# A change to a kernel

A Trainium2 kernel in Tile. Each change is traced through the code before it is run; then its result is given, and at the end why.

## The inputs

From the reference program:

~~~python
D_MODEL = 1024
BATCH = 1
SEQ = 512
DEPTH = 2
HEAD_DIM = 64
NSA_HEADS = 8
NSA_KV_GROUPS = 2
NSA_HPG = NSA_HEADS // NSA_KV_GROUPS
CMP_LEN = 32
CMP_STRIDE = 16
CMP_HIDDEN = 256
SEL_BLOCK = 64
SEL_TOPK = 16
WINDOW = 512
NSA_QBLOCK = 64
FORCE_BONUS = 1e4
GLA_HEADS = 4
GLA_DK = 32
GLA_DV = 64
GLA_RANK = 16
GLA_TAU = 16.0
GLA_CHUNK = 64
SG_GROUPS = 4
SG_CH = 64
SG_CHUNK = 128
NSA_W = NSA_HEADS * HEAD_DIM
GLA_W = GLA_HEADS * GLA_DV
SG_W = SG_GROUPS * SG_CH
D_MIX = NSA_W + GLA_W + SG_W
KV_W = NSA_KV_GROUPS * HEAD_DIM
IN_SIZES = (NSA_W, KV_W, KV_W, KV_W, KV_W, KV_W, KV_W, NSA_HEADS * 3,
            GLA_HEADS * GLA_DK, GLA_HEADS * GLA_DK, GLA_W, GLA_RANK, GLA_W, 2 * SG_W)
D_IN = sum(IN_SIZES)
D_FF = -(-8 * D_MODEL // (3 * 256)) * 256
ROPE_THETA = 10000.0
NORM_EPS = 1e-6
kernel_name = "hybrid_nsa_gla_gmlp_trunk"
_drawn_inputs = setup_inputs
def setup_inputs(seed: int = 0) -> dict:
    key = jax.random.key(seed)
    ks = jax.random.split(key, 32)
    L = DEPTH
    res = (2.0 * DEPTH) ** -0.5
    def nrm(k, shape, scale):
        return jax.random.normal(k, shape, jnp.float32) * scale
    def gain(k, shape):
        return 1.0 + nrm(k, shape, 0.02)
    return {
        "x": nrm(ks[0], (BATCH, SEQ, D_MODEL), 1.0),
        "attn_norm": gain(ks[1], (L, D_MODEL)),
        "w_in": nrm(ks[2], (L, D_MODEL, D_IN), D_MODEL ** -0.5),
        "cmp_pos_k": nrm(ks[3], (L, CMP_LEN, HEAD_DIM), 0.1),
        "cmp_w1_k": nrm(ks[4], (L, CMP_LEN * HEAD_DIM, CMP_HIDDEN), (CMP_LEN * HEAD_DIM) ** -0.5),
        "cmp_w2_k": nrm(ks[5], (L, CMP_HIDDEN, HEAD_DIM), CMP_HIDDEN ** -0.5),
        "cmp_pos_v": nrm(ks[6], (L, CMP_LEN, HEAD_DIM), 0.1),
        "cmp_w1_v": nrm(ks[7], (L, CMP_LEN * HEAD_DIM, CMP_HIDDEN), (CMP_LEN * HEAD_DIM) ** -0.5),
        "cmp_w2_v": nrm(ks[8], (L, CMP_HIDDEN, HEAD_DIM), CMP_HIDDEN ** -0.5),
        "gla_w_up": nrm(ks[9], (L, GLA_RANK, GLA_HEADS * GLA_DK), GLA_RANK ** -0.5),
        "gla_b_up": nrm(ks[10], (L, GLA_HEADS * GLA_DK), 0.1),
        "gla_norm": gain(ks[11], (L, GLA_DV)),
        "sg_ln_g": gain(ks[12], (L, SG_W)),
        "sg_ln_b": nrm(ks[13], (L, SG_W), 0.02),
        "sg_w": nrm(ks[14], (L, SG_GROUPS, SG_CHUNK, SG_CHUNK), SG_CHUNK ** -0.5),
        "sg_b": 1.0 + nrm(ks[15], (L, SG_GROUPS, SG_CHUNK), 0.1),
        "w_out": nrm(ks[16], (L, D_MIX, D_MODEL), D_MIX ** -0.5 * res),
        "ffn_norm": gain(ks[17], (L, D_MODEL)),
        "w_gate": nrm(ks[18], (L, D_MODEL, D_FF), D_MODEL ** -0.5),
        "w_up": nrm(ks[19], (L, D_MODEL, D_FF), D_MODEL ** -0.5),
        "w_down": nrm(ks[20], (L, D_FF, D_MODEL), D_FF ** -0.5 * res),
        "final_norm": gain(ks[21], (D_MODEL,)),
    }
def setup_inputs(seed=0):
    import zlib
    import numpy as np
    out = dict(_drawn_inputs(seed))
    spreads = {}
    factors = {'attn_norm': 4.717,
     'cmp_pos_k': 8.0,
     'cmp_pos_v': 12.782,
     'gla_b_up': 5.962,
     'gla_norm': 8.0,
     'sg_ln_g': 8.0,
     'sg_ln_b': 8.0,
     'ffn_norm': 4.949,
     'final_norm': 7.546}
    for name, (base, spread) in spreads.items():
        noise = np.random.default_rng([zlib.crc32(name.encode()), seed]).standard_normal(out[name].shape)
        drawn = base * np.exp(spread * noise) if base else spread * noise
        out[name] = __import__('jax').numpy.asarray(drawn.astype(out[name].dtype))
    for name, factor in factors.items():
        out[name] = (out[name] * factor).astype(out[name].dtype)
    return out
~~~

## The kernel

This version passes the check below. Parts that the changes do not touch are left out, as marked.

~~~python
import math
from contextlib import ExitStack
import numpy as np
import concourse.bass as bass
import concourse.tile as tile
from concourse import mybir
from concourse._compat import with_exitstack
F32 = mybir.dt.float32
F32R = mybir.dt.float32r
BF16 = mybir.dt.bfloat16
I32 = mybir.dt.int32
U8 = mybir.dt.uint8
AF = mybir.ActivationFunctionType
ALU = mybir.AluOpType
AX = mybir.AxisListType
P = 128
SEQ = 512
D = 1024
L = 2
KT = D // P
NT = SEQ // P
DFF = 2816
NF = DFF // P
H = 8
G = 2
HD = 64
NC_ = 31
GH = 4
DK = 32
DV = 64
EPS = 1e-6
NEG = -1e30
WPRI = 400
WU = (5, 2, 1)
EPRI = 600
EP = {}
JS = 3
XPOOL = (1,)
WPOOL = {}
WSITE = {}
XKP = ()
SORD = (3, 2, 1, 0)
TT = "tttt"
ATAGS = "gggggggg"
OT = "o"
P0B = (3, 3, 2, 2)
PREP = {(0, 0): (("q", 0), ("q", 1)), (0, 1): (("c", 0),), (0, 3): (("d", 0),), (1, 0): (("q", 2),), (2, 0): (("q", 3),), (2, 3): (("c", 1),),
        (4, 0): (("d", 1),)}
NBOTH = 2
ISP = (3, 1, 0)
ISA = (2,)
PBK = {"g": 2, "s": 3, "t": 2, "o": 1}
JG = ((0,), (1,), (2, 3))
BTAGS = "ggsssgto"
# ... lines 55 to 60 stand in the diff
def shape_constants():
    half = HD // 2
    inv = (1.0 / (np.float32(10000.0) ** (np.arange(half, dtype=np.float32) / np.float32(half)))).astype(np.float32)
    def rope_tab(pos):
        ang = (pos.astype(np.float32)[:, None] * inv[None, :]).astype(np.float32).astype(np.float64)
        c, s = np.cos(ang), np.sin(ang)
        return np.concatenate([c, c, -s, s], axis=1).astype(np.float32)
    tok = rope_tab(np.arange(SEQ)).reshape(NT, P, 2, HD).transpose(1, 2, 0, 3)
    rope = np.ascontiguousarray(tok).reshape(P, 2 * NT * HD)
    cend = np.arange(NC_) * 16 + 31
    ct = rope_tab(np.concatenate([cend, cend]))
    ropec = np.zeros((P, 2 * HD), np.float32)
    ropec[: 2 * NC_] = ct
    j = np.arange(P)
    i = np.arange(P)
    tsel = np.zeros((P, 9, P), np.float32)
    lmask = np.zeros((P, 7, 64), np.float32)
    for l, s in enumerate(LEVELS):
        for t in range(P):
            b = t // (2 * s) * (2 * s)
            m = b + s
            if t >= m:
                tsel[m : t + 1, l, t] = 1
            else:
                tsel[t + 1 : m, l, t] = 1
        up = np.array([b * 2 * s + s + r for b in range(P // (2 * s)) for r in range(s)])
        ub = up // (2 * s)
        lmask[:, l, :] = ((j[:, None] // (2 * s) == ub[None, :]) & (j[:, None] % (2 * s) < s)).astype(np.float32)
    tsel[:, 7, :] = j[:, None] > i[None, :]
    tsel[:, 8, :] = j[:, None] <= i[None, :]
    eye8 = np.eye(P, dtype=np.float32)
    masks8 = np.concatenate([lmask.reshape(P, 448), eye8], axis=1)
    t = np.arange(SEQ).reshape(NT, P)
    cm = np.zeros((P, NT, 32), np.float32)
    for n in range(NT):
        bad = (np.concatenate([cend, [10 ** 6]])[None, :] > t[n][:, None])
        cm[:, n, :] = np.where(bad, NEG, 0.0)
    mb = np.concatenate([np.eye(P), cm.reshape(P, -1)], axis=1).astype(np.float32)
    hones = np.zeros((P, GH), np.float32)
    for h in range(GH):
        hones[h * DK : (h + 1) * DK, h] = 1
    triu = (j[:, None] <= i[None, :]).astype(np.float32)
    fold = np.zeros((2, 64, 2 * NC_), np.float32)
    r31 = np.arange(NC_)
    fold[0, 0, :] = 1
    fold[0, 1 + r31, r31] = 1
    fold[0, 33 + r31, NC_ + r31] = 1
    fold[1, r31, r31] = 1
    fold[1, 32 + r31, NC_ + r31] = 1
    fold[1, 63, :] = 1
    fold = np.repeat(fold, 2, axis=1).transpose(1, 0, 2)
    cf = np.concatenate([rope, ropec, triu, hones,
                         np.ones((P, 1), np.float32), fold.reshape(P, -1)], axis=1).astype(np.float32)
    r64 = np.arange(64)
    am = np.zeros((64, SEQ), np.float32)
    am[:] = np.tile(np.where(i[None, :] < 2 * r64[:, None], MHI, np.where(i[None, :] == 2 * r64[:, None], 1.0, 0.0)), (1, NT))
    bb = np.zeros((64, P), np.float32)
    bb[r64, 2 * r64] = -MBIG / MHI
    bb[r64, 2 * r64 + 1] = -MBIG
    bm = np.zeros((64, 7, P), np.float32)
    for c in MDIAG:
        bm[:, c, :] = bb
    return {"am": am, "bm": bm.reshape(64, 7 * P), "eye": np.eye(P, dtype=np.float32), "cf": cf, "tsel": tsel.reshape(P, -1), "cm": np.concatenate([masks8, mb], axis=1).astype(np.float32)}
class K:
    pass
@with_exitstack
def trunk_kernel(ctx: ExitStack, tc: tile.TileContext, a, out):
    nc = tc.nc
    sq_d = 1.0 / D
    cp = ctx.enter_context(tc.tile_pool(name="cp", bufs=1))
    wp = ctx.enter_context(tc.tile_pool(name="wp", bufs=1))
    kp = ctx.enter_context(tc.tile_pool(name="kp", bufs=1))
    sm = ctx.enter_context(tc.tile_pool(name="sm", bufs=1))
    pp = ctx.enter_context(tc.tile_pool(name="pp", bufs=1, space=bass.MemoryType.PSUM))
    uid = [0]
    def nm(s):
        uid[0] += 1
        return f"{s}_{uid[0]}"
    PB = PBK
    banks = pp.tile([P, 8, 512], F32, name="banks")
# ... lines 141 to 145 left out
    def small(n, tag, bufs=4, dt=F32):
        return sm.tile([P, n], dt, tag=tag, name=nm(tag), bufs=bufs)
    sm.tile([P, 32], F32, name="pad_sm")
    ident = cp.tile([P, P], F32, name="ident")
# ... lines 150 to 173 left out
        cmr = wp.tile([P, 1024], F32, tag="raw", name="cmr", bufs=3)
# ... lines 175 to 188 left out
    q.dma_start(ident, a["eye"])
# ... lines 190 to 195 left out
    gtr = nc.tensor.transpose(gps0[:, 0:16], ga_raw, ident[0:16, 0:16])
# ... lines 197 to 200 left out
    def load_vectors():
# ... lines 202 to 209 left out
        nc.tensor.transpose(vps[:, 0:P], raw0[:, 0:P], ident)
# ... lines 211 to 221 left out
    xT = cp.tile([P, KT, SEQ], F32, name="xT")
# ... lines 223 to 247 left out
    def kt_tile():
        return kp.tile([P, 2, 2, SEQ], F32R, tag="kt", name=nm("kt"), bufs=6)
# ... lines 250 to 262 left out
            raw = wp.tile([P, 1024], F32, tag="raw", name=nm("raw"), bufs=3)
        loads(raw)
        return w_split(n, raw, pri, hl)
    def w_split(n, raw, pri=WPRI, hl=None):
        if hl is None:
            hl = wp.tile([P, 2, 1024], F32R, tag="hl", name=nm("hl"), bufs=4)
# ... lines 269 to 278 left out
        hl = w_unit(nk * w, loads, pri, raw, hl)
# ... lines 280 to 286 left out
    class Norm:
        def __init__(self):
            self.acc = sm.tile([P, SEQ], F32, tag="nacc", name=nm("nacc"), bufs=1)
            self.n = 0
        def add(self, src):
            if self.n == 0:
                nc.scalar.activation(self.acc, src, AF.Square)
            else:
                s = sm.tile([P, SEQ], F32, tag="nsq", name=nm("nsq"), bufs=1)
# ... lines 296 to 307 left out
        def broadcast(self):
            ps = psum("t")
            for t in range(NT):
                nc.tensor.transpose(ps[:, t * P : (t + 1) * P], self.r[:, t : t + 1].to_broadcast([P, P]), ident)
            rb = sm.tile([P, SEQ], F32, tag="rb", name=nm("rb"), bufs=1)
# ... lines 313 to 325 left out
    with tc.tile_pool(name="x0", bufs=1, reuse_waits="tile") as xp:
# ... lines 327 to 339 left out
        first = x_pair(0, 0, 256)
        er = []
        def e_load(q, k0):
            raw = xp.tile([P, D], F32, name=nm("er"))
            er.append((k0, 2, raw))
# ... lines 345 to 348 left out
        held = e_load(nc.sync, 2)
        tc.add_manual_dep(held.ins, first.ins.name, mybir.DependencyInfo(mybir.DependencyClass.Sync, mybir.DependencyReason.DATA),
                          reason="first loads alone")
        with tc.issue_after(held.ins):
# ... lines 353 to 358 left out
        def turn(n, m0, tag):
            ps = psum(tag)
            for m in range(2):
                for t in range(2):
                    nc.tensor.transpose(ps[:, (2 * m + t) * P : (2 * m + t + 1) * P], xs_[n][:, t, (m0 + m) * P : (m0 + m + 1) * P], ident)
            tk = slice(2 * n * P, (2 * n + 2) * P)
            hls = [[xkt[m0 // 2][:, m, s_, tk] for s_ in range(2)] for m in range(2)]
# ... lines 366 to 371 left out
            def keep():
                (nc.vector.tensor_copy if n else nc.scalar.copy)(xT[:, m0 : m0 + 2, tk], ps.rearrange("p (m t) -> p m t", m=2))
            return keep
        def weights(n):
            k0, nk, raw = er[n]
            hl = wp.tile([P, 2, 1024], F32R, tag="hl", name=nm("hl"), bufs=4)
# ... lines 378 to 381 left out
            eu.append((hl.rearrange("p s (k c) -> p s k c", k=2), k0, nk))
            return last
        pw = [psum("g") for _ in range(2)]
        with tc.issue_after(gtr.ins):
            keeps = [turn(0, 0, "s")]
        with tc.issue_after(his[0].ins):
            last = weights(0)
        for n in range(4):
            for p, q in ((0, 0), (1, 0), (0, 1)):
                for kk in range(2):
                    for t in range(2):
                        ins = nc.tensor.matmul(pw[t], xkt[n][:, kk, p, t * P : t * P + P], eu[n][0][:, q, kk, :],
                                               start=n == 0 and p + q + kk == 0, stop=n == 3 and q == 1 and kk == 1)
                with tc.issue_after(ins.ins):
                    if p + q == 0:
                        if n < 3:
                            keeps.append(turn(0, 2 * n + 2, "sst"[n]))
                            last = weights(n + 1)
                        else:
                            with tc.issue_after(los[0].ins):
                                sumsq(0)
                                sumsq(1)
                            keeps.append(turn(1, 0, "s"))
                    elif n == 3:
                        keeps.append(turn(1, 2 if p else 4, "os"[q]))
                        with tc.issue_after(his[0].ins):
# ... lines 408 to 410 left out
        with tc.issue_after(ins.ins):
            keeps.append(turn(1, 6, "s"))
# ... lines 413 to 424 left out
    class Ops:
        def __init__(self, gcols, kts, fp):
# ... lines 427 to 429 left out
            self.t = {5: kt_tile(), 6: kt_tile(), 7: fp.tile([P, 2, 2, SEQ], F32R, name=nm("op7"))}
        def at(self, i, kt, s_):
            if i in self.t:
                c = kt % 2 * 256
                return self.t[i][:, kt // 2, s_, c : c + 256]
            c = 256 if i in (3, 4) else 0
            return self.kts[(2 if i in (2, 4) else 0) + kt // 2][:, kt % 2, s_, c : c + 256]
        def need(self, i):
# ... lines 438 to 441 left out
            for kt in range(4):
# ... lines 443 to 446 left out
                a_, s_ = self.a[:, kt, :], self.s[:, kt, :]
                if i == 5:
                    nc.scalar.activation(a_, x21, AF.Copy, scale=g0)
                    stt(s_, x22, g1, a_, op0=ALU.mult, op1=ALU.subtract)
                    split_psum(hi, lo, s_)
                elif i == 6:
                    stt(s_, x11, g0, s_, op0=ALU.mult, op1=ALU.add)
                    turned(hi, lo, s_)
# ... lines 455 to 457 left out
                elif i == 0:
                    stt(s_, x12, g1, s_, op0=ALU.mult, op1=ALU.subtract)
                else:
                    turned(hi, lo, s_)
    def o_transposed(src, kt):
        for kk in range(2):
            ps = psum("t")
            for t in range(NT):
                nc.tensor.transpose(ps[:, t * P : (t + 1) * P], src[:, t, kk * P : (kk + 1) * P], ident)
            split_psum(kt[:, kk, 0, :], kt[:, kk, 1, :], ps)
    def mixer(l, norm, xkt, eu=None):
# ... lines 469 to 515 left out
        def units(c0, w, nks):
            us, k0 = [], 0
            for nk in nks:
                us.append((w_rows(w_in, k0 * P, nk, c0, w), k0, nk))
                k0 += nk
            return us
        with tc.tile_pool(name=f"mx{l}", bufs=1, reuse_waits="tile") as mp:
            def tmp(n=SEQ, dt=F32):
                return mp.tile([P, SEQ], dt, tag="tmp", name=nm("tmp"), bufs=6)[:, 0:n]
# ... lines 525 to 533 left out
            with tc.tile_pool(name=f"ma{l}", bufs=1, reuse_waits="tile") as ap:
                uv = ap.tile([P, NT, SEQ], F32, name=nm("uv"))
# ... lines 536 to 550 left out
                for g in range(4):
                    nc.tensor.transpose(wps[:, g * P : (g + 1) * P], wraw[:, g * P : (g + 1) * P], ident)
# ... lines 553 to 611 left out
                    raw = wp.tile([P, 1024], F32, tag="raw", name=nm("raw"), bufs=3)
# ... lines 613 to 626 left out
                def compressed(w_i):
# ... lines 628 to 642 left out
                    if w_i == 0:
# ... lines 644 to 655 left out
                        nc.tensor.transpose(kps[:, 0:62], kcd[0:62].rearrange("p a d -> p (a d)"), ident[0:62, 0:62])
# ... lines 657 to 697 left out
                def c1_units():
                    us, k0 = [], 0
                    for nk in (3, 3, 2):
# ... lines 701 to 706 left out
                        us.append((hl[:, :, 0 : nk * 296].rearrange("p s (k c) -> p s k c", k=nk), k0, nk))
# ... lines 708 to 711 left out
                def turn_ga(t):
                    nc.tensor.transpose(gps[0:17, t * P : (t + 1) * P], gas[t], ident)
# ... lines 714 to 734 left out
                ghl = [mp.tile([P, SEQ], F32R, tag="qr", name=nm("ghl"), bufs=4) for _ in range(2)]
                split_psum(ghl[0], ghl[1], gd)
                qkT = [mp.tile([P, SEQ], F32, tag="qr", name=nm("gqk"), bufs=4) for _ in range(2)]
# ... lines 738 to 769 left out
            with tc.tile_pool(name=f"mg{l}", bufs=1, reuse_waits="tile") as gp:
# ... lines 771 to 793 left out
                for n in range(2):
                    ats.append(gp.tile([P, GH, P], F32, name=nm("at")))
# ... lines 796 to 798 left out
                def logits(t, groups):
                    E = Es.get(t)
                    if E is None:
                        E = Es[t] = gp.tile([P, 9, P], F32, tag="E", name=nm("E"), bufs=2)
                    for n in groups:
# ... lines 804 to 807 left out
                        ins = nc.scalar.activation(E[:, c0:c1, :].rearrange("p l i -> p (l i)"), ps, AF.Exp, scale=1.0 / 16)
                    return ins
                def factors(t):
                    E = Es[t]
# ... lines 812 to 824 left out
                def diagonal(t):
                    for h in range(GH):
                        nc.scalar.activation(ats[t % 2][:, h, :], ident, AF.Copy, scale=diag[:, t, h : h + 1])
                def pick(t):
# ... lines 829 to 831 left out
                    for lv in reversed(range(2, 7)):
# ... lines 833 to 837 left out
                        ins = nc.vector.copy_predicated(av, mv, ps.rearrange("p h (b s) -> p h b s", s=s))
                    return ins
# ... lines 840 to 850 left out
                def carry(t):
                    E = Es[t]
                    kps = banks[:, 7, 0:P]
                    nc.tensor.transpose(kps, E[:, 7, :], ident)
# ... lines 855 to 866 left out
                with tc.issue_after(logits(0, (0, 1)).ins):
                    diagonal(0)
                factors(0)
                for t in range(NT):
# ... lines 871 to 886 left out
                    if t < NT - 1:
                        with tc.issue_after(picked.ins):
# ... lines 889 to 903 left out
            with tc.tile_pool(name=f"mt{l}", bufs=1, reuse_waits="tile") as tp_:
                km2 = [tp_.tile([P, 2, SEQ], F32R, name=nm("km2")) for _ in range(G)]
                km1 = [tp_.tile([P, 2, 7, P], F32R, name=nm("km1")) for _ in range(G)]
                qm1 = [tp_.tile([P, SEQ], F32R, name=nm("qm1")) for _ in range(GH)]
# ... lines 908 to 911 left out
                def prep_k(g, b):
                    kd = tmp()
                    c = (b * G + g) * HD
                    nc.vector.tensor_copy(kd.rearrange("p (t r d) -> p t r d", t=NT, r=2),
                                          kr[:, :, c : c + HD].unsqueeze(2).to_broadcast([P, NT, 2, HD]))
                    ps = psum("t")
                    for t in range(NT):
                        nc.tensor.transpose(ps[:, t * P : (t + 1) * P], kd[:, t * P : (t + 1) * P], ident)
                    hi = km2[g][64:128, b, :]
                    nc.scalar.copy(hi, ps[64:128, :])
                    nc.vector.tensor_tensor(km2[g][0:64, b, :], ps[64:128, :], hi.bitcast(F32), op=ALU.subtract)
                for g in range(G):
                    for b in range(2):
                        prep_k(g, b)
                    hi = km2[g][64:128].rearrange("p b (n c) -> p b n c", c=P)
# ... lines 927 to 932 left out
                def ev_q(t, ps):
                    q3 = ps.rearrange("p (h d) -> p h d", h=H)
                    rc = rq[:, t : t + 1]
                    t1 = mp.tile([P, SEQ], F32, tag="qr", name=nm("qr"), bufs=4)
                    t2 = tmp()
                    a1 = t1.rearrange("p (h d) -> p h d", h=H)
                    a2 = t2.rearrange("p (h d) -> p h d", h=H)
                    nc.vector.scalar_tensor_tensor(a1, q3, rc, cosb[:, t, :].unsqueeze(1).to_broadcast([P, H, 64]),
                                                   op0=ALU.mult, op1=ALU.mult)
                    nc.vector.scalar_tensor_tensor(a2[:, :, 0:32], q3[:, :, 32:64], rc,
                                                   sinb[:, t, 0:32].unsqueeze(1).to_broadcast([P, H, 32]),
                                                   op0=ALU.mult, op1=ALU.mult)
                    nc.vector.scalar_tensor_tensor(a2[:, :, 32:64], q3[:, :, 0:32], rc,
                                                   sinb[:, t, 32:64].unsqueeze(1).to_broadcast([P, H, 32]),
                                                   op0=ALU.mult, op1=ALU.mult)
                    (nc.vector if t == NT - 1 else nc.gpsimd).tensor_tensor(t1, t1, t2, op=ALU.add)
                    qrs.append(t1)
                site("q")
                proj_tok(units(C_Q, 512, (2, 2, 2, 2)), 512, ev_q, inside=lambda: o_transposed(osb, okt[2]))
                qst = [kp.tile([P, GH, SEQ], F32R, tag="kt", name=nm("qst"), bufs=6) for _ in range(G)]
                def prep_q(hp):
                    ps = psum("t")
                    for t in range(NT):
                        nc.tensor.transpose(ps[:, t * P : (t + 1) * P], qrs[t][:, hp * P : (hp + 1) * P], ident)
                    for hh in range(2):
                        hs = slice(64 * hh, 64 * hh + 64)
                        h = 2 * hp + hh
                        q_ = qst[h // GH][:, h % GH, :]
                        nc.scalar.copy(q_[0:64], ps[hs, :])
                        nc.vector.tensor_tensor(q_[64:128], ps[hs, :], q_[0:64].bitcast(F32), op=ALU.subtract)
                pcT, pcs = {}, {}
                def prep_c(g):
                    pc = tmp()
                    pc3 = pc.rearrange("p (a c) -> p a c", c=32)
                    for i2 in range(2):
                        cs = psum("s")
                        cv = cs.rearrange("p (a s c) -> p a s c", s=2, c=32)
                        for a_ in range(8):
                            i, h4 = 2 * i2 + a_ // 4, a_ % 4
                            qs = qst[g][:, h4, i * P : (i + 1) * P]
                            nc.tensor.matmul(cv[:, a_], qs, kcst[:, :, g, :], start=a_ == 0, stop=False, skip_group_check=True)
                        for b_ in range(2):
                            nc.tensor.matmul(cv[:, 4 * b_ : 4 * b_ + 4, 0, :], identb,
                                             cmask[:, 2 * i2 + b_, :].unsqueeze(1).to_broadcast([P, 4, 32]),
                                             start=False, stop=b_ == 1, skip_group_check=True)
                        pv = pc3[:, 8 * i2 : 8 * i2 + 8, :]
                        nc.scalar.copy(pv, cv[:, :, 0, :])
                        nc.vector.tensor_tensor(pv, pv, cv[:, :, 1, :], op=ALU.add)
                    nmx = small(16, "cnm", 2)
                    nc.vector.tensor_reduce(nmx, pc3, axis=AX.X, op=ALU.max)
                    nc.vector.tensor_scalar(nmx, nmx, -1e29, None, op0=ALU.max)
                    nc.vector.tensor_tensor(pc3, pc3, nmx.unsqueeze(2).to_broadcast([P, 16, 32]), op=ALU.subtract)
                    nc.scalar.activation(pc, pc, AF.Exp)
                    cd = small(16, "cd", 2)
                    nc.vector.tensor_reduce(cd, pc3, axis=AX.X, op=ALU.add)
                    nc.vector.tensor_scalar(cd, cd, 0.5, None, op0=ALU.max)
                    nc.vector.reciprocal(cd, cd)
                    gvw = gates.rearrange("p t (h b) -> p t h b", b=3)[:, :, g * GH : (g + 1) * GH, 0]
                    nc.vector.tensor_tensor(cd.rearrange("p (t h) -> p t h", t=NT), cd.rearrange("p (t h) -> p t h", t=NT),
                                            gvw, op=ALU.mult)
                    nc.vector.tensor_tensor(pc3, pc3, cd.unsqueeze(2).to_broadcast([P, 16, 32]), op=ALU.mult)
                    pcs[g] = pc
                def prep_d(g):
                    ps = psum("t")
                    for i in range(NT):
                        nc.tensor.transpose(ps[:, i * P : (i + 1) * P], pcs[g][:, i * P : (i + 1) * P], ident)
                    if g == 0:
                        pt = tp_.tile([P, 2, SEQ], F32R, name=nm("pcT"))
                        pt = [pt[:, 0, :], pt[:, 1, :]]
                    else:
                        pt = [mp.tile([P, SEQ], F32R, tag="qr", name=nm("pcT"), bufs=4) for _ in range(2)]
                    split_psum(pt[0], pt[1], ps)
                    pcT[g] = pt
                def prep(h, at):
                    for f, i in PREP.get((h, at), ()):
                        if f == "q":
                            prep_q(i)
                        elif f == "c":
                            prep_c(i)
                        else:
# ... lines 1013 to 1018 stand in the diff
                    kt = okt[hp // 2]
                    oc = tmp()
                    for hh in range(2):
                        h = 2 * hp + hh
                        g, h4 = h // GH, h % GH
                        prep(h, 0)
                        qa = qm1[h % GH]
                        for n in range(h, h + 2) if h < H - 1 else ():
                            if n == 0 or n > h:
                                load_q(n)
                        O = psum(OT[h % len(OT)])
                        first = True
                        for br in range(2):
                            if br == 1:
                                prep(h, 2)
                            if br == 0:
                                dens = [small(NT, "den", 4) for _ in range(2)]
                                both = []
                                for i in range(NBOTH):
                                    n = P * (i + 1)
                                    S = psum("s")
# ... lines 1040 to 1047 stand in the diff
                                    for b_ in range(2):
                                        p_ = tp_.tile([P, n], F32, tag=f"P{i}", name=nm("P"), bufs=P0B[i])
                                        nc.scalar.activation(p_, S3[:, b_], AF.Exp, bias=nmx[:, b_ : b_ + 1],
                                                             accum_out=dens[b_][:, i : i + 1])
                                        pb.append(p_)
                                    both.append(pb)
                            den = dens[br]
                            ps_ = [pb[br] for pb in both]
                            for i in range(NBOTH, NT):
                                n = P * (i + 1)
                                S = psum("s")
# ... lines 1059 to 1066 stand in the diff
                                nc.scalar.activation(p_, S[:, 0:n], AF.Exp, bias=nmx, accum_out=den[:, i : i + 1])
                                ps_.append(p_)
                            if br == 0:
                                prep(h, 1)
                            rc, rr = small(NT, "rc", 4), small(1, "rr", 4)
                            nc.vector.reciprocal(rc, den)
                            nc.gpsimd.tensor_tensor(rr, rc[:, 2:3], gates[:, 2:3, 3 * h + 1 + br], op=ALU.mult)
                            for i in SORD:
                                if i in ISP:
                                    nc.gpsimd.tensor_scalar(ps_[i], ps_[i], rc[:, i : i + 1], gates[:, i, 3 * h + 1 + br : 3 * h + 2 + br], op0=ALU.mult, op1=ALU.mult)
                                else:
                                    nc.scalar.activation(ps_[i], ps_[i], AF.Copy, scale=rr)
                            lhc = vcb[:, g, h4].rearrange("p s d -> p (s d)")
                            for js in (JG if h == 0 and br == 0 else JG[::-1]):
                                T = psum(TT[js[0]])
# ... lines 1082 to 1088 stand in the diff
                                    split_psum(pt[:, 0, :], pt[:, 1, :], T[:, 0:c])
                                else:
# ... lines 1091 to 1106 stand in the diff
                                    first = False
                                    c += n
                        prep(h, 3)
                        hs = slice(64 * hh, 64 * hh + 64)
                        ls = slice(64 - 64 * hh, 128 - 64 * hh)
                        if h == 0:
                            nc.tensor.matmul(O, lhc, pcT[g][0], start=False, stop=False)
                            nc.tensor.matmul(O, lhc, pcT[g][1], start=False, stop=True)
# ... lines 1115 to 1120 stand in the diff
        site("o%d" % k0)
        for mq in range(KT // 2):
            u = w_rows(a["w_out"][l], k0 * P, 4, mq * 256, 256)
            for b in range(2):
                ps = psum(tags[2 * mq + b])
                for kk in range(4):
                    o_ = okt[(k0 + kk) // 2]
                    mm3(ps, u[:, 0, kk, b * P : (b + 1) * P], u[:, 1, kk, b * P : (b + 1) * P],
                        o_[:, kk % 2, 0, :], o_[:, kk % 2, 1, :], kk == 0, kk == 3)
                residual_out(2 * mq + b, ps, g_ffn(l), kts, nrm, mq > 1)
        if nrm is not None:
            with tc.issue_after(last_hi[0].ins):
                for m in range(4, KT):
                    nrm.add(xT[:, m, :])
    def token_major(xt):
        for t in range(NT):
            for h in range(2):
                ps = psum("t")
                for m in range(4):
                    nc.tensor.transpose(ps[:, m * P : (m + 1) * P], xT[:, 4 * h + m, t * P : (t + 1) * P], ident)
                nc.scalar.copy(xt[:, t, h * 512 : (h + 1) * 512], ps)
    def down_tok(l, xt, fl, acts):
        for h in range(2):
            c = slice(h * 512, (h + 1) * 512)
            def two(k):
                def loads(raw):
                    n = 2 if fl[k + 1] == fl[k] + 1 else 1
                    for i in range(0, 2, n):
                        r0 = fl[k + i] * P
                        nc.sync.dma_start(raw[:, i * 512 : (i + n) * 512].rearrange("p (k c) -> p k c", k=n),
                                          a["w_down"][l][r0 : r0 + n * P, c].rearrange("(k p) c -> p k c", p=P))
                return w_unit(1024, loads).rearrange("p s (k c) -> p s k c", k=2)
            us = [two(k) for k in range(0, len(acts), 2)]
            for tp in range(2):
                ps = [psum(x) for x in ("tt", "ot", "to", "tt")[2 * h + tp]]
                for k, b in sorted(((k, b) for k in range(len(acts)) for b in range(2)), key=lambda i: i[0] + 2 * i[1]):
                    tk = slice((2 * tp + b) * P, (2 * tp + b + 1) * P)
                    u = us[k // 2][:, :, k % 2, :]
                    mm3(ps[b], acts[k][:, 0, tk], acts[k][:, 1, tk], u[:, 0], u[:, 1], k == 0, k == len(acts) - 1)
                for b in range(2):
                    nc.vector.tensor_tensor(xt[:, 2 * tp + b, c], xt[:, 2 * tp + b, c], ps[b], op=ALU.add)
    def finish(l, fp, xt, fl, acts, after):
        nk = len(acts)
        gf = fp.tile([P, D], F32, tag="act", name="gf", bufs=8)
        nc.scalar.dma_start(gf, a["final_norm"].rearrange("(o d) -> o d", o=1).to_broadcast([P, D]))
        us = []
        for k in range(nk):
            hl = kt_tile().rearrange("p a b c -> p a (b c)") if k < 2 else None
            raw = fp.tile([P, 1024], F32, tag="wy", name=nm("wy"), bufs=2) if k < 2 else None
            if k < 2:
                with tc.issue_after(after.ins):
                    us.append(w_rows(a["w_down"][l], fl[k] * P, 1, 0, D, 0, raw, hl)[:, :, 0, :])
            else:
                us.append(w_rows(a["w_down"][l], fl[k] * P, 1, 0, D, 0, raw, hl)[:, :, 0, :])
        for t in range(NT):
            tk = slice(t * P, (t + 1) * P)
            ps = [psum(x) for x in ("gg", "ss", "so", "tt")[t]]
            cuts = ((0, 512), (512, 1024)) if t < NT - 1 else ((0, 512), (512, 768), (768, 1024))
            nh = len(cuts)
            if nh == 3:
                ps.append(psum("s"))
            kh = [(k, h) for k in range(nk) for h in range(2)] if t < NT - 1 else [(k, h) for h in range(nh) for k in range(nk)]
            for k, h in kh:
                c0, c1 = cuts[h]
                u = us[k][:, :, c0:c1]
                mm3(ps[h][:, 0 : c1 - c0], acts[k][:, 0, tk], acts[k][:, 1, tk], u[:, 0], u[:, 1], k == 0, k == nk - 1)
            ss = small(NT, "nvar", 2)
            pre = small(NT, "nv", 2)[:, 0:1]
            ygt = [fp.tile([P, SEQ], F32, tag="ft", name=nm("yg"), bufs=6) for _ in range(2)]
            ys = ygt
            for h, (c0, c1) in enumerate(cuts):
                c = slice(c0, c1)
                y = xt[:, t, c]
                nc.vector.tensor_tensor(y, y, ps[h][:, 0 : c1 - c0], op=ALU.add)
                sq = fp.tile([P, SEQ], F32, tag="ft", name=nm("fsq"), bufs=6)
                nc.scalar.activation(sq[:, 0 : c1 - c0], y, AF.Square, accum_out=ss[:, h : h + 1])
                yg = ygt[c0 // 512][:, c0 % 512 : c0 % 512 + c1 - c0]
                (nc.vector if t == NT - 1 else nc.gpsimd).tensor_tensor(yg, y, gf[:, c], op=ALU.mult)
                if h < nh - 1:
                    nc.vector.tensor_scalar(pre, ss[:, 0:1], -0.5 * sq_d, -0.5 * EPS, op0=ALU.mult, op1=ALU.add) if h == 0 else \
# ... lines 1201 to 1206 left out
            nc.sync.dma_start(out[0, tk, 0:512], xt[:, t, 0:512])
            nc.vector.tensor_scalar(xt[:, t, 512:D], ys[1], r, None, op0=ALU.mult)
            nc.scalar.dma_start(out[0, tk, 512:D], xt[:, t, 512:D])
    def ffn(l, fp, norm, kts, ops, kts_next, nrm_next, g_next):
        site("ffn")
        HF = DFF // 2
        def t_():
            return fp.tile([P, SEQ], F32, tag="ft", name=nm("ft"), bufs=6)
        hp_, hn_, cc = small(NT, "rh", 2), small(NT, "rq", 2), small(NT, "cc", 2)
        zb0 = fp.tile([P, KT, SEQ], F32, name=nm("zb"))
# ... lines 1217 to 1224 left out
        def plain_block(fl):
            acts, rb = [], None
            steps = [5, 6, 7, 0]
            def through(pss):
# ... lines 1229 to 1234 left out
                act = fp.tile([P, 2, SEQ], F32R, tag="act", name=nm("act"), bufs=8)
                split_psum(act[:, 0, :], act[:, 1, :], ux)
                acts.append(act)
            for n, f in enumerate(fl):
                pss, us = [], []
                for mat, tag in (("w_gate", "g"), ("w_up", "s")):
                    u = w_rows(a[mat][l], 0, 8, f * P, P)
                    pss.append(psum(tag))
                    us.append(u)
# ... lines 1244 to 1246 left out
                for bk in ks:
# ... lines 1248 to 1253 left out
                    ins = mm3(pss[b], us[b][:, 0, k, :], us[b][:, 1, k, :], x_[:, k % 2, 0, :], x_[:, k % 2, 1, :], k == 0, k == KT - 1)
# ... lines 1255 to 1258 left out
                if n and steps:
                    ops.need(steps.pop(0))
            return acts
        def quads(mat, c0, w, copy, use, pri=WPRI):
# ... lines 1263 to 1270 left out
                    return wp.tile([P, 1024], F32, tag="raw", name=nm("raw"), bufs=3)
# ... lines 1272 to 1274 left out
            def plain(k0, half):
                us = []
                for u in range(2):
                    raw = raw_("raw", 3)
                    load(raw, k0, half, u)
                    us.append(view(w_split(2 * w, raw, pri)))
                return us
            def summed(k0, half, k1, half1, tag):
                raws, us = [], []
                for u in range(2):
# ... lines 1285 to 1287 left out
                    raws.append(raw)
                    us.append(view(w_split(2 * w, raw, pri)))
                return raws, us
            def product(i, us, ps, start, stop):
                for tt in range(2):
                    tk = slice(tt * P, (tt + 1) * P)
                    for kt in range(4):
                        u = us[kt // 2][:, :, kt % 2, :]
                        mm3(ps[tt][:, 0:w], ops.at(i, kt, 0)[:, tk], ops.at(i, kt, 1)[:, tk], u[:, 0], u[:, 1],
# ... lines 1297 to 1307 left out
            C = [psum(x) for x in "so"]
            X, us = summed(0, 0, 0, 1, "wx")
            product(5, us, C, True, True)
            yield
            Y, us = [], []
            for u in range(2):
# ... lines 1314 to 1317 left out
                Y.append(raw)
                us.append(view(w_split(2 * w, X[u], pri)))
# ... lines 1320 to 1325 left out
            with tc.high_priority(offset=EPRI):
                for tt in range(2):
                    use(2 + tt, 1, copy(2 + tt, 1, A[tt][:, 0:w]), C[tt][:, 0:w])
            yield
            us = [view(w_split(2 * w, Y[u], pri)) for u in range(2)]
            product(3, us, C, False, True)
            with tc.high_priority(offset=EPRI):
                for tt in range(2):
                    use(tt, 1, c12[tt], C[tt][:, 0:w])
            yield
            us = []
            for u in range(2):
# ... lines 1338 to 1341 left out
                us.append(view(w_split(2 * w, X[u], pri)))
# ... lines 1343 to 1373 left out
        def turned(n, half):
            f0, nb = parts[n]
            res = []
            for b in range(nb):
                ps = psum("tsto"[b])
                for t in range(NT):
                    nc.tensor.transpose(ps[:, t * P : (t + 1) * P], zb[:, 2 * t + half, b * P : (b + 1) * P], ident)
                act = fp.tile([P, 2, SEQ], F32R, tag="act", name=nm("act"), bufs=8)
                split_psum(act[:, 0, :], act[:, 1, :], ps)
                res.append(act)
# ... lines 1384 to 1404 left out
        for n, (f0, nb) in enumerate(parts):
# ... lines 1406 to 1437 left out
            for m in range(KT):
                e = early[m] if last and m < 2 else down_m(fl, acts, m, nb, w, last)
                ps = list(e)[-1]
                if last and m % 2 == 0:
                    kts_next.append(kt_tile())
# ... lines 1443 to 1460 left out
def kernel(**inputs):
# ... lines 1462 to 1471 left out
    out = nc.dram_tensor("out_0_dram", (1, SEQ, D), F32, kind="ExternalOutput").ap()
# ... lines 1473 to 1476 left out
~~~

## The check

Each version is built for the chip and then run in the instruction-level simulator with its race detector on. The run must end, and the outputs must be finite and agree with the reference within bounds. A version can fail by a data race, a semaphore race, a deadlock, NaN or inf, wrong values, a read of memory that it has not written, or a refusal by the build. The simulator fills memory that was never written with NaN and refuses most reads of bytes that still belong to an earlier tile. Tile gives a tile its slot at its first write; tiles of one tag take their slots in the order in which the code first writes them, while other ready work may be reordered; a deadlock over slots is found when the kernel is built.

## Change 1, to the kernel above

~~~diff
--- before.py
+++ after.py
@@ -55,6 +55,7 @@
 PARTS = ((0, 3), (3, 4), (7, 4))
 MBIG, MHI = 2.0 ** 48, 2.0 ** 78
 MDIAG = (1, 4, 5, 6)
+PIPE = (("T2", 0), ("S0", 2), ("S1", 2), ("S2", 1), ("T1", 0), ("S3", 1), ("C", 0), ("V2", 0), ("T0", 0), ("V1", 0), ("V0", 0))
 LEVELS = (64, 32, 16, 8, 4, 2, 1)
 C_Q, C_KC, C_VC, C_KS, C_GT, C_GQ, C_GV, C_GA, C_GR, C_UV = (
     0, 512, 640, 768, 1280, 1304, 1560, 1816, 1832, 2088)
@@ -1013,6 +1014,9 @@
                             prep_d(i)
                 def load_q(h):
                     (nc.gpsimd.tensor_copy if h > 1 else nc.scalar.copy)(qm1[h % GH][0:64], qst[h // GH][0:64, h % GH, :])
+                steps = {}
+                def step(key, ins):
+                    steps.setdefault(key, []).append(ins.ins)
                 for hp in range(H // 2):
                     if hp % 2 == 0:
                         okt[hp // 2] = kt_tile()
@@ -1040,8 +1044,8 @@
                                     S3 = S[:, 0 : 2 * n].rearrange("p (b k) -> p b k", b=2)
                                     tk = slice(i * P, (i + 1) * P)
                                     kd = km1[g][:, :, 0:2, :] if i else km1[g][:, :, 6, :]
-                                    nc.tensor.matmul(S3, qst[g][:, h4, tk], km2[g][:, :, 0:n], start=True, stop=False)
-                                    nc.tensor.matmul(S3, qa[:, tk], kd, start=False, stop=True)
+                                    step((f"S{i}", 2 * h), nc.tensor.matmul(S3, qst[g][:, h4, tk], km2[g][:, :, 0:n], start=True, stop=False))
+                                    step((f"S{i}", 2 * h), nc.tensor.matmul(S3, qa[:, tk], kd, start=False, stop=True))
                                     nmx = small(2, "nmx", 8)
                                     nc.vector.tensor_reduce(nmx, S3, axis=AX.X, op=ALU.max, negate=True)
                                     pb = []
@@ -1059,8 +1063,8 @@
                                 tk = slice(i * P, (i + 1) * P)
                                 kd = km1[g][:, br, 0:6, :]
                                 kd = kd.rearrange("p (n s) c -> p n s c", s=2)[:, :, 0, :] if i == 2 else kd.rearrange("p (o x) c -> p o x c", o=2)[:, :, 0:3:2, :]
-                                nc.tensor.matmul(S[:, 0:n], qst[g][:, h4, tk], km2[g][:, br, 0:n], start=True, stop=False)
-                                nc.tensor.matmul(S[:, 0:n], qa[:, tk], kd, start=False, stop=True)
+                                step((f"S{i}", 2 * h + br), nc.tensor.matmul(S[:, 0:n], qst[g][:, h4, tk], km2[g][:, br, 0:n], start=True, stop=False))
+                                step((f"S{i}", 2 * h + br), nc.tensor.matmul(S[:, 0:n], qa[:, tk], kd, start=False, stop=True))
                                 nmx = small(1, "nmx", 8)
                                 nc.vector.tensor_reduce(nmx, S[:, 0:n], axis=AX.X, op=ALU.max, negate=True)
                                 p_ = tp_.tile([P, n], F32, tag=f"P{i}", name=nm("P"), bufs=P0B[i])
@@ -1082,7 +1086,7 @@
                                 c = 0
                                 for j in js:
                                     for i in range(j, NT):
-                                        nc.tensor.transpose(T[:, c : c + P], ps_[i][:, j * P : (j + 1) * P], ident)
+                                        step((f"T{js[0]}", 2 * h + br), nc.tensor.transpose(T[:, c : c + P], ps_[i][:, j * P : (j + 1) * P], ident))
                                         c += P
                                 if js[0] < JS:
                                     pt = mp.tile([P, 2, c], F32R, tag="PT", name=nm("PT"), bufs=3)
@@ -1091,16 +1095,16 @@
                                     pf = mp.tile([P, c], F32, tag="PT", name=nm("PT"), bufs=3)
                                     nc.scalar.copy(pf, T[:, 0:c])
                                 if first and h > 0:
-                                    nc.tensor.matmul(O, lhc, pcT[g][0], start=True, stop=False)
-                                    nc.tensor.matmul(O, lhc, pcT[g][1], start=False, stop=False)
+                                    step(("C", 2 * h), nc.tensor.matmul(O, lhc, pcT[g][0], start=True, stop=False))
+                                    step(("C", 2 * h), nc.tensor.matmul(O, lhc, pcT[g][1], start=False, stop=False))
                                     first = False
                                 c = 0
                                 for j in js:
                                     n = SEQ - j * P
                                     lhs = vst[:, j, br, g].rearrange("p s d -> p (s d)")
                                     if js[0] < JS:
-                                        nc.tensor.matmul(O[:, j * P : SEQ], lhs, pt[:, 0, c : c + n], start=first, stop=False)
-                                        nc.tensor.matmul(O[:, j * P : SEQ], lhs, pt[:, 1, c : c + n], start=False, stop=h > 0 and br == 1 and j == 0)
+                                        step((f"V{js[0]}", 2 * h + br), nc.tensor.matmul(O[:, j * P : SEQ], lhs, pt[:, 0, c : c + n], start=first, stop=False))
+                                        step((f"V{js[0]}", 2 * h + br), nc.tensor.matmul(O[:, j * P : SEQ], lhs, pt[:, 1, c : c + n], start=False, stop=h > 0 and br == 1 and j == 0))
                                     else:
                                         nc.tensor.matmul(O[:, j * P : SEQ], lhs.bitcast(F32), pf[:, c : c + n],
                                                          start=False, stop=False)
@@ -1115,6 +1119,12 @@
                         nc.scalar.copy(oc[hs, :], O[ls, :])
                         nc.vector.tensor_tensor(oc[hs, :], oc[hs, :], O[hs, :], op=ALU.add)
                     split_psum(kt[:, hp % 2, 0, :], kt[:, hp % 2, 1, :], oc)
+                order = [(s_, u + lag) for u in range(-4, 2 * H + 4) for s_, lag in PIPE if (s_, u + lag) in steps]
+                for prev, then in zip(order, order[1:]):
+                    for later in steps[then]:
+                        for earlier in steps[prev]:
+                            tc.add_manual_dep(later, earlier.name, mybir.DependencyInfo(
+                                mybir.DependencyClass.NoSync, mybir.DependencyReason.DATA), reason="attention order")
             return okt
     def out_proj(l, okt, k0, kts, nrm, tags=None):
         tags = tags or ATAGS
~~~

### Trace

1. The diff, hunk by hunk.
 - `PIPE` is new: eleven (step, lag) pairs. It touches no memory.
 - `steps` and `step(key, ins)` are new: a dict of instruction lists, made once per mixer call, before the head pairs.
 - The S0/S1 matmuls are recorded under `(f"S{i}", 2 * h)`. They write PSUM tag "s" (3 banks). Operands are unchanged.
 - The S2/S3 matmuls are recorded under `2 * h + br`, on the same banks.
 - The transposes into `T` are recorded as `T{js[0]}`. They write PSUM tag "t" (2 banks, `TT = "tttt"`).
 - The `C` matmuls (only for h > 0) and the V matmuls into `O` are recorded. `O` has tag "o", 1 bank.
 - After all heads, `order` is formed and `add_manual_dep` adds NoSync edges between consecutive groups.
 No shape, pool, operand or allocation changes. The only new effect is the set of edges.

2. Direction of an edge. The passing code calls `tc.add_manual_dep(held.ins, first.ins.name, ...)` with reason "first loads alone", so the first argument is the one held behind the named one. The diff passes `later, earlier.name`, with `earlier` from `steps[prev]` and `later` from `steps[then]`. Each group therefore comes after the previous group in `order`. `step` stores `ins.ins`, and `.name` is read from it, the same kinds of object as in the passing call. The form closes as legal.

3. Which keys exist. H = 8, so u + lag matters for 0 to 15.
 - S0 and S1 exist at even units only: 0, 2, ..., 14.
 - S2, S3, T0, T1, T2 exist at 0 to 15.
 - `js[0] < JS` holds for 0, 1 and 2 with JS = 3, so V0, V1, V2 exist at 0 to 15, and the `else` branch with `pf` never runs.
 - C exists at 2, 4, ..., 14. For h = 0 the C products stay outside `steps`, after `prep(h, 3)`.
 The range `-4..19` covers every key, and the filter `in steps` drops the rest. No KeyError arises.

4. First trips of `order`, by hand.
 - u = -2: S0(0), S1(0).
 - u = -1: S2(0), S3(0).
 - u = 0: T2(0), S0(2), S1(2), S2(1), T1(0), S3(1), V2(0), T0(0), V1(0), V0(0).
 - u = 1: T2(1), S2(2), T1(1), S3(2), V2(1), T0(1), V1(1), V0(1).
 Within every unit the order is T2 before T1 before T0, and V2 before V1 before V0.

5. Does the code write those groups in that direction? The loop is `for js in (JG if h == 0 and br == 0 else JG[::-1])`, with `JG = ((0,), (1,), (2, 3))`. For units 1 to 15 the reversed form gives T2, V2, T1, V1, T0, V0. That moves T1 ahead of V2 and T0 ahead of V1, but never T0 ahead of T2. For unit 0 (h = 0, br = 0) the unreversed form runs: T0, V0, T1, V1, T2, V2. `PIPE` asks for the opposite there, so unit 0 needs following.

6. Unit 0, the accumulator. At h = 0, `first = True` and the C branch is skipped by `if first and h > 0`. The first V matmul is V0(0): `O[:, j * P : SEQ]` with j = 0, all 512 columns, `start=first`. It opens the group on `O`. V1(0) then writes columns 128 to 511, and V2(0) writes 256 to 511 (j = 2) and 384 to 511 (j = 3), all with `start=False`. The framework tracks write-after-write from the access history in code order, so V2(0) depends on V0(0) through the shared columns of `O`. The new edges run V2(0) -> T0(0) -> V1(0) -> V0(0), each waiting on the one before. So V0(0) waits for V2(0), and V2(0) waits for V0(0). That is a cycle.

7. Could that cycle vanish if two TensorE writes of one bank got no recorded edge? A second path is independent of it. V0(0) reads `pt` from `split_psum` of `T`, and `T` is filled by T0(0); that adds no conflict by itself. The PSUM tag "t" has 2 banks, by `PBK`. Unit 0 takes three `T` tiles in code order: T0, T1, T2. No `prep` call or other "t" user lies inside the `js` loop. Three tiles over two banks make one pair share a bank, and under rotation T2 takes T0's bank. T2(0) must then wait until `split_psum(pt[:, 0, :], pt[:, 1, :], T[:, 0:c])` has read T0's values, so T2(0) comes after T0(0). The new edges put T0(0) after V2(0), after S3(1), after T1(0), and so on back to T2(0). Again a cycle, this one through a different engine's read. The bank choice in `psum` is left out, so rotation is inferred from the counts.

8. Is NoSync a way out? NoSync says that no semaphore wait is generated; it still orders the instructions. TensorE issues matmuls in program order and they complete in that order, as the Trainium skill's TensorE page states, so an edge between these TensorE instructions needs no semaphore. The scheduler must still find one TensorE sequence that satisfies all edges, and none exists for V0(0) and V2(0).

9. The score groups. For h = 1, `order` puts S0(2), S1(2) before S2(1), S3(1), although the code writes units 0 and 1 of head 0 first. Tag "s" has 3 banks. Counting requests from head 0: S0, S1, S2, S3 are 0 to 3; `prep_c(0)` at (0, 1) takes 4 and 5; S2(1), S3(1) are 6 and 7; S0(2), S1(2) are 8 and 9. Under rotation modulo 3, request 9 shares the bank of request 6. S1(2) then needs the maxima and exps of S2(1) to have read that bank, while the edge makes S2(1) wait for S1(2). This is a further cycle if `psum` rotates. A middle pair repeats it: head 1 takes 8 to 13 and head 2's S0(4), S1(4) would be 14 and 15. S2(3) is 12 and shares with 15, yet `order` at u = 2 puts S1(4) ahead of S2(3). `psum` is unseen, so this stays secondary to step 6.

10. Last trips. At u = 14 the order is T2(14), S2(15), T1(14), S3(15), C(14), V2(14), T0(14), V1(14), V0(14). C(14) opens `O` with `start=True` before V2(14), as in the code. At u = 15: T2, T1, V2, T0, V1, V0, with the `stop` on V0 (j = 0, br = 1) last. The accumulation order is sound there. Does head 7's C wait for the single `O` bank of head 6? V0(13) precedes C(14) in `order`, and the evacuation reads by `nc.scalar.copy(oc[hs, :], O[ls, :])` depend on nothing later. That closes cleanly.

11. Operands of the early groups. S0(2), S1(2) read `qm1[1]`, written by `load_q(1)` at h = 0 from `qst[0]`, itself filled for heads 0 and 1 by `prep_q(0)`. Both come before them in code and need no unit 0 result. No cycle and no unwritten read there. Races are not a concern either: the data edges remain, and NoSync edges only add order.

12. Weighing. The firmest fault is step 6: in head 0, branch 0, the code emits V0, V1, V2 over overlapping columns of one bank, with `start` on V0, while `PIPE` demands V2, V1, V0. The "t" bank reuse of step 7 closes a second cycle on the same unit, and the "s" order of step 9 probably closes more. None depends on schedule timing. The scheduler is expected to run out of ready instructions while building, before any value can be computed. The forecast is a deadlock found at the build.

Verdict before the run: it deadlocks (chance of passing: 4 in 100).

### Result

The version deadlocked.

~~~text
DeadlockException: Deadlock detected!
Tile hl_472_3185 (needed by I-3186, InstTensorCopy from kernel.py::271) is waiting for a slot of tag 'hl' of pool 'wp' (bufs=4); all of that tag's slots are held by hl_447_3013, hl_450_3052, hl_454_3093, hl_456_3128.
Tile raw_477_3246 (needed by I-3247, InstDMACopy from kernel.py::278) is waiting for a slot of tag 'raw' of pool 'wp' (bufs=3); all of that tag's slots are held by raw_471_3183, raw_473_3188, raw_475_3241.
If the tiles on a line above must be live at the same time, raise bufs= for their tag or give some of them another tag.
  line 1483, in kernel: with _tile.TileContext(nc) as tc:
~~~

## Trying a fix

Step 6 found it: `V2(0)` ahead of `V0(0)` closes the cycle. The queued-up `hl` (4) and `raw` (3) slots behind `hl_472_3185` and `raw_477_3246` are likely its aftermath. Steps 7 and 9 name the same slip on tags "t" and "s"; both are mended.

~~~diff
--- before.py
+++ after.py
@@ -56,5 +56,6 @@
 MBIG, MHI = 2.0 ** 48, 2.0 ** 78
 MDIAG = (1, 4, 5, 6)
-PIPE = (("T2", 0), ("S0", 2), ("S1", 2), ("S2", 1), ("T1", 0), ("S3", 1), ("C", 0), ("V2", 0), ("T0", 0), ("V1", 0), ("V0", 0))
+PIPE = (("T2", 0), ("S2", 1), ("T1", 0), ("S3", 1), ("S0", 2), ("S1", 2), ("C", 0), ("V2", 0), ("T0", 0), ("V1", 0), ("V0", 0))
+FLIP = {"T2": "T0", "T0": "T2", "V2": "V0", "V0": "V2"}
 LEVELS = (64, 32, 16, 8, 4, 2, 1)
 C_Q, C_KC, C_VC, C_KS, C_GT, C_GQ, C_GV, C_GA, C_GR, C_UV = (
@@ -1120,5 +1121,5 @@
                         nc.vector.tensor_tensor(oc[hs, :], oc[hs, :], O[hs, :], op=ALU.add)
                     split_psum(kt[:, hp % 2, 0, :], kt[:, hp % 2, 1, :], oc)
-                order = [(s_, u + lag) for u in range(-4, 2 * H + 4) for s_, lag in PIPE if (s_, u + lag) in steps]
+                order = [(FLIP.get(s_, s_) if u + lag == 0 else s_, u + lag) for u in range(-4, 2 * H + 4) for s_, lag in PIPE if (s_, u + lag) in steps]
                 for prev, then in zip(order, order[1:]):
                     for later in steps[then]:
~~~

Unit 0 now runs T0, T1, T2 and V0, V1, V2, and the score groups run S2(1), S3(1), S0(2), S1(2), so every bank tag is taken in code order. The pipelining across units stays. P0 with 3 buffers holds: S0(2) needs T0(0) only before S3(2). The remaining risk is the unseen `psum` and instructions outside `steps`, such as `prep_c`; by count of banks they fit, so a pass is likelier than not. Chance of passing: 80 in 100.

The patched version passed the check.

The run confirms that the two edits together let the build order the program and the outputs agree, though the patched version was not run on a chip. Neither edit was run alone, so the reordering of the score groups, which guesses at the left-out `psum`, is not proven. The patch cures the cycle on `O`. It gives up issuing S0(2), S1(2) ahead of S2(1), S3(1), and the like pairs of every later head; the lag of 2 and unit 0's place in the chain stay.

## Why change 1 failed

The rule: the build must find one order that satisfies the data dependences of the written code, the order of first writes within each tag and the added edges. For unit 0 none exists, as shown by `for js in (JG if h == 0 and br == 0 else JG[::-1])` against the fixed `PIPE`. A NoSync edge saves a semaphore wait, but it still orders. Before the change none of these edges existed, so unit 0 could keep its own written order.

On a chip. The build stops while the instructions are being ordered, so no program exists and nothing reaches a chip.

The trace in hindsight. Step 6 decided it, on printed lines alone, and steps 2 and 8 hold with it: they fix the direction of an edge and show that NoSync gives no way out. Steps 7 and 9 rest on rotation in `psum`, whose body is left out, and the trace says so; their counts agree when recounted. Step 7 passes over one more cycle, which the printed lines carry. The `pt` tiles share tag "PT", whose first writes keep code order, so the split of `T2(0)` waits for the split of `T0(0)`. The edges put `T0(0)` after `V2(0)`, which reads the split of `T2(0)`. The failing run settles that the build finds a deadlock, but its message names only the tags `hl` and `raw`, so it does not say which cycle stopped the build, and the link from those slots to unit 0 is inferred. The patched version has none of these cycles: unit 0 keeps its written order among its T steps and among its V steps, and S0(2), S1(2) come after S3(1). Its pass does not show that the second and third cycles were real.

To carry over. When a change chains instructions in a fixed order by manual edges, compare that order with the written order unit by unit, the exceptional first unit included. Check every pair tied by a data dependence, a reused PSUM bank or slot, or the first-write order of a tag, directly or through another engine, for a chain of edges that runs against it.
